# A change to a kernel

A Trainium2 kernel in raw Bass. Each change is traced through the code before it is run; then its result is given, and at the end why.

## The inputs

From the reference program:

~~~python
D_MODEL = 2048
BATCH = 1
SEQ = 256
DEPTH = 1
GRID_W = 64
CTX_LEN = 256
HEAD_DIM = 128
N_Q_HEADS = 16
N_KV_HEADS = 4
Q_PER_KV = N_Q_HEADS // N_KV_HEADS
ATTN_WIDTH = N_Q_HEADS * HEAD_DIM
KV_WIDTH = N_KV_HEADS * HEAD_DIM
N_FOURIER_GROUPS = 4
FOURIER_GROUP_DIM = 256
FOURIER_WIDTH = N_FOURIER_GROUPS * FOURIER_GROUP_DIM
N_BRANCHES = 2
Q_END = ATTN_WIDTH
K_END = Q_END + KV_WIDTH
V_END = K_END + KV_WIDTH
F_END = V_END + FOURIER_WIDTH
IN_WIDTH = F_END + N_BRANCHES * D_MODEL
D_FF = 4 * D_MODEL
N_MOD = 6
Q_BLOCK = 128
ROPE_THETA = 10000.0
ROPE_AXIS_PAIRS = HEAD_DIM // 4
EPS = 1e-6
kernel_name = 'hybrid_gqa_fnet_adaln_prefix_block'
_drawn_inputs = setup_inputs
def setup_inputs(seed: int = 0) -> dict:
    key = jax.random.key(seed)
    ks = jax.random.split(key, 17)
    def nrm(k, shape, scale):
        return jax.random.normal(k, shape, dtype=jnp.float32) * scale
    return {
        'x': nrm(ks[0], (BATCH, SEQ, D_MODEL), 1.0),
        'c': nrm(ks[1], (BATCH, D_MODEL), 1.0),
        'ctx': nrm(ks[2], (BATCH, CTX_LEN, D_MODEL), 1.0),
        'c_ctx': nrm(ks[3], (D_MODEL,), 1.0),
        'w_ada': nrm(ks[4], (DEPTH, D_MODEL, N_MOD * D_MODEL), 0.5 * D_MODEL ** -0.5),
        'b_ada': nrm(ks[5], (DEPTH, N_MOD * D_MODEL), 0.02),
        'norm1_g': 1.0 + nrm(ks[6], (DEPTH, D_MODEL), 0.02),
        'w_in': nrm(ks[7], (DEPTH, D_MODEL, IN_WIDTH), D_MODEL ** -0.5),
        'q_norm_g': 1.0 + nrm(ks[8], (DEPTH, HEAD_DIM), 0.02),
        'k_norm_g': 1.0 + nrm(ks[9], (DEPTH, HEAD_DIM), 0.02),
        'w_attn_o': nrm(ks[10], (DEPTH, ATTN_WIDTH, D_MODEL), ATTN_WIDTH ** -0.5),
        'w_fourier': nrm(ks[11], (DEPTH, FOURIER_WIDTH, D_MODEL), FOURIER_WIDTH ** -0.5),
        'w_out': nrm(ks[12], (DEPTH, D_MODEL, D_MODEL), D_MODEL ** -0.5),
        'norm2_g': 1.0 + nrm(ks[13], (DEPTH, D_MODEL), 0.02),
        'w1': nrm(ks[14], (DEPTH, D_MODEL, D_FF), D_MODEL ** -0.5),
        'w2': nrm(ks[15], (DEPTH, D_FF, D_MODEL), D_FF ** -0.5),
        'final_norm_g': 1.0 + nrm(ks[16], (D_MODEL,), 0.02),
    }
def setup_inputs(seed=0):
    import zlib
    import numpy as np
    out = dict(_drawn_inputs(seed))
    spreads = {}
    factors = {'ctx': 6.324,
     'norm1_g': 8.0,
     'q_norm_g': 8.0,
     'k_norm_g': 8.0,
     'norm2_g': 5.904,
     'final_norm_g': 2.914}
    for name, (base, spread) in spreads.items():
        noise = np.random.default_rng([zlib.crc32(name.encode()), seed]).standard_normal(out[name].shape)
        drawn = base * np.exp(spread * noise) if base else spread * noise
        out[name] = jnp.asarray(drawn.astype(out[name].dtype))
    for name, factor in factors.items():
        out[name] = (out[name] * factor).astype(out[name].dtype)
    return out
~~~

## The kernel

This version passes the check below. Parts that the changes do not touch are left out, as marked.

~~~python
from contextlib import ExitStack
import numpy as np
import concourse.bass as bass
from concourse import mybir
F32 = mybir.dt.float32
F32R = mybir.dt.float32r
ALU = mybir.AluOpType
ACT = mybir.ActivationFunctionType
AX = mybir.AxisListType
P = 128
D = 2048
T = 256
TB = T // P
KT = D // P
HD = 128
# ... lines 16 to 18 left out
DFF = 4 * D
# ... lines 20 to 23 left out
NC = 1024
HC = 512
# ... lines 26 to 28 left out
RAW = 8
# ... lines 30 to 59 left out
M2 = M1 + N1 * KT
# ... lines 61 to 97 left out
STREAM = []
# ... lines 99 to 143 left out
S2 = len(STREAM)
# ... lines 145 to 173 left out
ROWS_FIRST = (0, 2, 1, 3)
# ... lines 175 to 178 left out
NP = DFF // P // 2
PAIRS, PLAIN = [], []
# ... lines 181 to 186 left out
SEVENS = [i for i, pair in enumerate(PAIRS) if pair[2] is not None]
# ... lines 188 to 217 left out
KEYS_FROM = MISC.index(("mod", len(MODS) - 1)) + 1
# ... lines 219 to 234 left out
def block_program(nc, x, c, ctx_, c_ctx, w_ada, b_ada, norm1_g, w_in, q_norm_g, k_norm_g,
                  w_attn_o, w_fourier, w_out, norm2_g, w1, w2, final_norm_g,
                  identity, dft, rope_c, rope_s, out):
    with ExitStack() as stack:
# ... lines 239 to 241 left out
        for region, size in [("raw", RAW * NC * 4 // 1024), ("wh", 16), ("wl", 16), ("acc", 8), ("h", 32), ("x", 16), ("c", 32),
# ... lines 243 to 246 left out
        def place(name, shape, dt, region, skip=0):
            return nc.alloc_sbuf_tensor_at(name, shape, dt, offset=where[region] + skip)
# ... lines 249 to 255 left out
        raw = place("raw", [P, RAW, NC], F32, "raw")
# ... lines 257 to 300 left out
        hid = place("hid", [P, DFF // P, T], F32, "x")
        fsum = place("fsum", [P, 2, 4, T], F32, "f")
        g1row = place("g1row", [P, D], F32, "g1")
        dft_sb = place("dft_sb", [P, TB, 3 * FG], F32, "c")
        ropeC = place("ropeC", [P, TB, HD], F32, "g1", TB * 3 * FG * 4)
        ropeS = place("ropeS", [P, TB, HD], F32, "g1", TB * (3 * FG + HD) * 4)
        g2row = place("g2row", [P, D], F32, "p")
# ... lines 308 to 317 stand in the diff
        aL = place("aL", [P, 7, P], F32R, "acc", 7 * P * 4)
        res = place("res", [P, TB, D], F32, "x")
        ident = little("ident", [P, P])
        cols = little("cols", [P, P])
        th = little("th", [P, 2, KT])
        cc = little("cc", [P, KT, 2])
        mods = little("mods", [P, 2, KT, 2])
# ... lines 325 to 351 left out
        bank = [stack.enter_context(nc.psum_tensor(f"bank{i}", [P, HC], F32)) for i in range(8)]
# ... lines 353 to 366 left out
        def seven_bank(c, b):
            return 4 * (1 - c) + b
        def last_bank(i):
            n, half, t = PARTS[i]
            return bank[plain_bank(n, 2 * half + t)]
        def gate_cols(i):
            n, half, _ = PARTS[i]
            return g2row[:, n * NC + half * HC:n * NC + (half + 1) * HC]
        def sem(name):
            return stack.enter_context(nc.semaphore(name))
# ... lines 377 to 381 left out
        raw_full = [sem(f"raw_full{i}") for i in range(RAW)]
# ... lines 383 to 404 left out
        gemm_done = sem("gemm_done")
# ... lines 406 to 444 left out
        z_full = sem("z_full")
        z_free = sem("z_free")
        a_sum = sem("a_sum")
        a_hi = sem("a_hi")
        a_lo = sem("a_lo")
        t_hi = sem("t_hi")
        t_lo = sem("t_lo")
# ... lines 452 to 457 stand in the diff
        xs_rest = sem("xs_rest")
        mean_ready = sem("mean_ready")
        rs2_ready = sem("rs2_ready")
        pre_ready = sem("pre_ready")
        res_ready = [sem(f"res_ready{i}") for i in range(8)]
        block = stack.enter_context(nc.Block())
        def misc_wait_full(eng, key):
            b, n = MISC_AT[key]
            eng.wait_ge(misc_full[b], n + 1)
            return bank[b]
# ... lines 468 to 470 left out
        def wait_bank(eng, ci, last, b):
            if b < 3:
                eng.wait_ge(bank_full, 3 * ci + b + 1)
            else:
                eng.wait_ge(gemm_done, last + 1)
        @block.sync
        def _(sp):
            def slot_free(s):
                if s < RAW:
                    return
                kind, a, k = STREAM[s - RAW]
                if kind == "M" and TILES[a][0] in MODS:
                    sp.wait_ge(gemm_done, a + 1)
                elif kind == "M":
                    sp.wait_ge(wl_done, NTH[a] + 1)
                elif kind == "W":
                    sp.wait_ge(wl_done, W1 + a * KT + k + 1)
                else:
                    sp.wait_ge(mac_step, a * KT + k + 1)
            def tile_source(m):
                name, k = TILES[m]
                r = slice(k * P, (k + 1) * P)
                if name in TWO_BLOCKS:
                    w, col = {"K": (w_in, K0), "V": (w_in, V0), "S": (w_ada, 0), "C": (w_ada, D)}[name[0]]
                    q, block0 = int(name[1]), 2 * k
                    if name in MODS:
                        col += q * HC
                    else:
                        block0 += 4 * q
                    return w[block0 * P:(block0 + 2) * P, col:col + HC].rearrange("(t p) n -> p t n", p=P)
# ... lines 501 to 505 left out
            for n in range(4):
                t, source = ((xt, x), (ct, ctx_))[n // 2]
                sp.dma_start(t[:, n % 2, :], source[n % 2 * P:(n % 2 + 1) * P, :]).then_inc(tokens_in[n], 16)
            for s, (kind, a, k) in enumerate(STREAM):
                if kind == "M" and a == G1_LOAD:
                    sp.wait_ge(row_zero, 1)
                    sp.dma_start(g1row[0:1, :], b_ada[2 * D:3 * D].rearrange("(p n) -> p n", p=1)).then_inc(g1_in, 16)
                if kind == "M" and a == G2_LOAD:
                    sp.wait_ge(row_zero, 2)
                    sp.dma_start(g2row[0:1, :], b_ada[5 * D:6 * D].rearrange("(p n) -> p n", p=1)).then_inc(g2_in, 16)
                if kind == "M" and a in X_LOAD:
                    n, t = divmod(X_LOAD[a], TB)
                    sp.wait_ge(gemm_done, LAST["A1"] + 1)
                    sp.dma_start(x1[:, t, n * NC:(n + 1) * NC], x[t * P:(t + 1) * P, n * NC:(n + 1) * NC]).then_inc(xr_in, 16)
# ... lines 520 to 524 left out
                elif kind == "W":
                    half, kk = divmod(k, KT // 2)
                    col = a * NC + half * HC
                    src = w1[kk * 2 * P:(kk + 1) * 2 * P, col:col + HC].rearrange("(t p) n -> p t n", p=P)
                else:
                    src = w_ada[k * P:(k + 1) * P, ADA_COLS[a] * NC:(ADA_COLS[a] + 1) * NC]
                dst = raw[:, s % RAW, :]
                if (kind == "M" and TILES[a][0] in TWO_BLOCKS) or (kind == "W" and a):
                    dst = dst.rearrange("p (t n) -> p t n", t=2)
                sp.dma_start(dst, src).then_inc(raw_full[s % RAW], 16)
            sp.wait_ge(x1_ready, 8)
            sp.dma_start(fgrow[:], final_norm_g.partition_broadcast(P)).then_inc(fg_in, 16)
            for n in range(N2):
# ... lines 538 to 543 stand in the diff
                sp.wait_ge(res_ready[i], 1)
                sp.dma_start(out[t * P:(t + 1) * P, col:col + HC], res[:, t, col:col + HC]).then_inc(stored, 16)
            sp.wait_ge(stored, 16 * 8)
        @block.gpsimd
        def _(pool):
            nc.gpsimd.memset(cc32[:], 0.0).then_inc(const_set, 1)
            nc.gpsimd.memset(half_neg[:], -0.5).then_inc(const_set, 1)
# ... lines 551 to 554 left out
            def then(ins):
                steps[0] += 1
                ins.then_inc(pool_step, 1)
                pool.wait_ge(pool_step, steps[0])
            def rstd(result, total, mean, width, n):
                then(nc.gpsimd.tensor_scalar(mean, total, 1.0 / width, EPS, ALU.mult, ALU.add))
# ... lines 561 to 569 left out
            def zero_row(row):
                nc.gpsimd.memset(row[:], 0.0).then_inc(row_zero, 1)
            def sum_row(jc):
                row = (g1row, g2row)[jc // 2 - 2]
                pool.wait_ge(mac_step, ROW_AFTER.get(jc, 8 * KT))
                nc.gpsimd.partition_all_reduce(row[:, jc % 2 * NC:(jc % 2 + 1) * NC], acc[:, jc % 2, :], P, bass.bass_isa.ReduceOp.add)\
                    .then_inc(row_done, 1)
            for ch in range(2):
                pool.wait_ge(sqq_ready, 16 * (ch + 1))
                pool.wait_ge(rstd_ready, 2 + ch)
                then(rstd(rsq[:, ch, :], ssq[:, ch, :], msum[:], HD, 16))
                then(nc.gpsimd.tensor_scalar(qs[:, ch, :], rsq[:, ch, :], SCALE, None, ALU.mult))
                nc.gpsimd.tensor_scalar(nqs[:, ch, :], qs[:, ch, :], -1.0, None, ALU.mult).then_inc(rstd_ready, 1)
# ... lines 583 to 589 left out
                pool.wait_ge(mean1_ready, t + 1)
                pool.wait_ge(rstd_ready, 4 + t)
                nc.gpsimd.tensor_tensor(rs1[:, t:t + 1], ss1[:, t, 5:6], half_neg[:, 0:1], ALU.pow).then_inc(rstd_ready, 1)
            pool.wait_ge(h2_lo, 9)
            sum_row(6)
            sum_row(7)
            pool.wait_ge(hid_ready, 4 + 2 * (N1 - 1))
# ... lines 597 to 602 stand in the diff
                nc.gpsimd.tensor_tensor(aF[:, 2, :], hid[:, k1, 0:P], hid[:, k1, P:T], ALU.subtract)
                then(nc.gpsimd.tensor_tensor(aF[:, 1, :], aF[:, 0, :], hid[:, k1, 0:P], ALU.add))
                nc.gpsimd.tensor_tensor(aF[:, 3, :], hid[:, k2, 0:P], aF[:, 1, :], ALU.subtract).then_inc(a_sum, 1)
            for t in range(TB):
                pool.wait_ge(mean_ready, t + 1)
                nc.gpsimd.tensor_tensor(rs2[:, t:t + 1], ss2[:, t, 5:6], half_neg[:, 0:1], ALU.pow).then_inc(rs2_ready, 1)
        @block.scalar
        def _(act):
# ... lines 611 to 627 left out
            nc.scalar.activation(cols[:], b0[:, 0:P], ACT.Copy).then_inc(misc_free[MISC_AT["vec", 0][0]], 1)
# ... lines 629 to 633 left out
            def split_hi(slot_wait, s, slot, n_raw):
                act.wait_ge(raw_full[s % RAW], n_raw)
                if slot_wait is not None:
                    act.wait_ge(gemm_done, slot_wait)
                nc.scalar.activation(slot, raw[:, s % RAW, :], ACT.Copy).then_inc(wh_done, 1)
            def modulate_hi(k):
# ... lines 640 to 648 left out
                for vv, dst in enumerate((hT, cT)):
                    n = 2 * k + vv
                    act.wait_ge(h_tmp, 2 * n + 2)
                    nc.scalar.activation(dst[0][:, 2 * k:2 * k + 2, :], hmod[:, vv, :, :], ACT.Copy).then_inc(h_hi, 1)
            def evacuate(name, func, dest, banks=range(4), **kw):
                for b in banks:
                    wait_bank(act, CI[name], LAST[name], b)
                    nc.scalar.activation(dest(b), bank[b][:], func, **kw).then_inc(bank_free, 1)
            def cut(t, col):
                return lambda b: t[:, b % 2, col + b // 2 * HC:col + (b // 2 + 1) * HC]
# ... lines 659 to 668 left out
            def token_copies(m):
                for key in XTR.get(m, []):
                    if key[0] == "x":
                        b = misc_wait_full(act, key)
                        f = 2 * key[1]
                        nc.scalar.activation(xhT[:, f:f + 2, :].rearrange("p f t -> p (f t)"), b[:], ACT.Copy)\
                            .then_inc(misc_free[MISC_AT[key][0]], 1)
            def mod_row(name):
                p, m = MODS.index(name), LAST[name]
                act.wait_ge(gemm_done, m + 1)
                if p >= 2:
                    misc_wait_full(act, ("mod", p - 2))
                nc.scalar.activation(modrow[:, p % 2, :], bank[MOD_BANK[name[0]]][:], ACT.Copy)\
                    .then_inc(modrow_ready, 1)
            def post(m):
# ... lines 684 to 692 left out
                if m == FIRST["F"] + 2:
                    act.wait_ge(gemm_done, LAST[f"V{QUARTERS - 1}"] + 1)
# ... lines 695 to 703 left out
                for t in KTR.get(m, ()):
                    b = misc_wait_full(act, ("k", t))
                    nc.scalar.activation(kT[0][:, :, t * P:(t + 1) * P], b[:].rearrange("p (h t) -> p h t", h=NKV),
                                         ACT.Copy).then_inc(k_hi, 1)
                if m == LAST["F"]:
                    evacuate("F", ACT.Copy, cut(fin, 0))
# ... lines 710 to 714 left out
                if m in FOUR2:
# ... lines 716 to 720 left out
                    nc.scalar.activation(yf[:, g % 2, :, 0:NE], even, ACT.Copy).then_inc(ye_ready, 1)
                if m in FOUR_LO:
                    g = FOUR_LO[m]
                    act.wait_ge(yf_ready, g + 1)
                    nc.scalar.activation(yT[0][:, 2 * g:2 * g + 2, :], yf[:, g % 2, :, :], ACT.Copy).then_inc(hi_done, 1)
# ... lines 726 to 737 left out
                if m in QTR:
                    ch, g = QTR[m]
                    b = misc_wait_full(act, ("q", (ch, g)))
                    nc.scalar.activation(qT0[:, 2 * ch + g % 2, :, g // 2 * P:(g // 2 + 1) * P],
                                         b[:].rearrange("p (h t) -> p h t", h=4), ACT.Copy).then_inc(q_hi, 1)
                if m + 1 in GATE_ENDS:
                    gate_out(m + 1, (0, 1))
                if m in SLOTS:
                    u = SLOTS[m]
                    if u < UNITS:
                        h, t = divmod(u, TB)
                        col = 8 * t + h % 8
# ... lines 750 to 779 left out
                for ch, g in MTR.get(m, ()):
                    b = misc_wait_full(act, ("m", (ch, g)))
                    f = 8 * ch + 2 * g
                    nc.scalar.activation(mT[0][:, f:f + 2, :].rearrange("p f t -> p (f t)"), b[:], ACT.Copy, scale=0.5)\
# ... lines 784 to 795 left out
            def modulate2_hi(g):
                (t, q), cols_t = XS_KEYS[g], slice(XS_KEYS[g][0] * P, (XS_KEYS[g][0] + 1) * P)
                def high(j0, j1):
                    nc.scalar.activation(h2T[0][:, 4 * q + j0:4 * q + j1, cols_t], hmod2[:, g % 2, j0:j1, :], ACT.Copy)\
# ... lines 800 to 805 left out
            def rest_scaled(t):
                act.wait_ge(rstd_ready, 5 + t)
                nc.scalar.activation(xs[:, t, NC:D], x1[:, t, NC:D], ACT.Copy, scale=rs1[:, t:t + 1]).then_inc(xs_rest, 1)
            token_copies(-1)
            for m in range(M1):
                if m == C0_END + 1:
                    mod_row("C0")
                if m in KV_OUT and KV_OUT[m] in ("K0", "V0"):
                    name = KV_OUT[m]
                    misc_wait_freed(act, ({"K": "x", "V": "c"}[name[0]], 7))
                    evacuate(name, ACT.Copy, lambda b: {"K": kraw, "V": v}[name[0]][:, b, :])
                if m == TURN0:
                    act.wait_ge(ol_done, 4)
                for mm in SPLIT_AT.get(m, []):
                    s = STREAM_AT["M", mm]
                    split_hi(None if BEFORE[mm] is None else BEFORE[mm] + 1, s, hi_slot(mm), 16 * (s // RAW + 1))
# ... lines 822 to 825 left out
            def hi_1(i, k):
                s = W1_AT[i, k]
                split_hi(i * KT + (M1 + k - SPL + 1), s, wh[:, k % SPL, :], 16 * (s // RAW + 1))
            def hidden(g):
                act.wait_ge(hT_full, g + 1)
                nc.scalar.activation(hid[:, 2 * g:2 * g + 2, :], bank[4 + g][:].rearrange("p (f t) -> p f t", f=2),
# ... lines 832 to 836 left out
            def hi_first(k):
                m, s = M1 + k, W1_AT[0, k]
                if BEFORE[m] is None:
                    act.wait_ge(gemm_done, LAST["A1"] + 1)
                split_hi(None if BEFORE[m] is None else BEFORE[m] + 1, s, hi_slot(m), 16 * (s // RAW + 1))
# ... lines 842 to 873 left out
            def tile_hi(n, width=NC):
                s = S2 + n
                act.wait_ge(raw_full[s % RAW], 16 * (s // RAW + 1))
                act.wait_ge(gemm_done, M2 + n - SPL + 1)
                nc.scalar.activation(wh[:, n % SPL, 0:width], raw[:, s % RAW, 0:width], ACT.Copy).then_inc(wh_done, 1)
            def plain_hi(i, p, x):
                if x >= 2:
                    act.wait_ge(gemm_done, M2 + 2 * PLAIN[x - 2] + 2)
                nc.scalar.activation(hidS[0][:, x % 2, :, :], hid[:, 2 * p:2 * p + 2, :], ACT.Copy).then_inc(hs_hi, 1)
                tile_hi(2 * i)
                tile_hi(2 * i + 1)
            def seven_hi(i, p, s):
                if s == 0:
                    act.wait_ge(row_done, 4)
                else:
                    act.wait_ge(gemm_done, M2 + 2 * SEVENS[s - 1] + 2)
                nc.scalar.activation(aH[:, 4:6, :], hid[:, 2 * p:2 * p + 2, 0:P], ACT.Copy).then_inc(a_hi, 1)
# ... lines 891 to 905 stand in the diff
                if i:
                    act.wait_ge(sq2_ready, i)
                nc.scalar.activation(junk_2[:], last_part(x1, i), ACT.Square, scale=D ** -0.5,
                                     accum_out=ss2[:, t, 2 * n + half:2 * n + half + 1]).then_inc(sq2_ready, 1)
            def last_scaled(i, n_pre):
                t = PARTS[i][2]
                act.wait_ge(pre_ready, n_pre)
                nc.scalar.activation(last_part(res, i), last_part(res, i), ACT.Copy, scale=rs2[:, t:t + 1]).then_inc(res_ready[i], 1)
            for i, (ps, p, s, x) in enumerate(PAIRS):
                if s is None:
# ... lines 916 to 937 left out
        def _(dve):
            steps = [0]
            def then(ins):
                steps[0] += 1
                ins.then_inc(dve_step, 1)
                dve.wait_ge(dve_step, steps[0])
            dve.wait_ge(tanh_ready, 1)
            then(nc.vector.tensor_scalar(th[:], th[:], 1.0, 0.5, ALU.add, ALU.mult))
            nc.vector.tensor_tensor(cc[:].rearrange("p k v -> p v k"), th[:],
                                    cols[:, 0:2 * KT].rearrange("p (v k) -> p v k", v=2), ALU.mult).then_inc(cc_ready, 1)
# ... lines 948 to 950 left out
            for n in range(4):
# ... lines 952 to 956 left out
                nc.vector.tensor_scalar(t[:, n % 2, :], t[:, n % 2, :], rsx[:, n:n + 1], None, ALU.mult)\
                    .then_inc(xn_ready, 1)
            def rope_tables(which):
                pair = gq[:, which, :].rearrange("p (j two) -> p j two", two=2)
                for t in range(TB):
                    then(nc.vector.tensor_tensor(tabC[:, t, :], ropeC[:, t, :], gq[:, which, :], ALU.mult))
                    s_in = ropeS[:, t, :].rearrange("p (j two) -> p j two", two=2)
                    s_out = tabS[:, t, :].rearrange("p (j two) -> p j two", two=2)
                    for e in range(2):
                        then(nc.vector.tensor_tensor(s_out[:, :, e], s_in[:, :, e], pair[:, :, 1 - e], ALU.mult))
            def add_groups(b, p):
                parts = b[:].rearrange("p (f g r) -> p f r g", f=4, g=GROUPS)[:, :, 0:2, :]
                then(nc.vector.tensor_reduce(modsum[:, p, :, :], parts, AX.X, ALU.add))
            def mod_columns(p):
                quarter, kind = divmod(p, 2)
# ... lines 972 to 977 left out
                if kind == 1:
                    misc_wait_freed(dve, ("mod", p))
                    for vv in range(2):
                        g = cols[:, 32 + 4 * quarter:36 + 4 * quarter]
                        ins = nc.vector.scalar_tensor_tensor(gain1[:, f, vv], mods[:, 1, f, vv], 1.0, g, ALU.add, ALU.mult)
                        if vv == 0:
                            then(ins)
                    ins.then_inc(gain_ready, 1)
            def hmods(k, vv):
                src = (xhT, chT)[vv]
                misc_wait_freed(dve, (("x", "c")[vv], k))
                for j in range(2):
                    f = 2 * k + j
                    nc.vector.tensor_scalar(hmod[:, vv, j, :], src[:, f, :], gain1[:, f, vv:vv + 1],
                                            mods[:, 0, f, vv:vv + 1], ALU.mult, ALU.add).then_inc(h_tmp, 1)
            def modulated_lo(k, vv):
# ... lines 994 to 996 left out
                nc.vector.tensor_tensor(dst[1][:, 2 * k:2 * k + 2, :], hmod[:, vv, :, :],
                                        dst[0][:, 2 * k:2 * k + 2, :].bitcast(F32), ALU.subtract).then_inc(h_lo, 1)
            def first_modulation():
# ... lines 1000 to 1005 left out
                for vv in range(2):
                    nc.vector.scalar_tensor_tensor(gain1[:, f, vv], mods[:, 1, f, vv], 1.0, cols[:, 32:36], ALU.add, ALU.mult)\
# ... lines 1008 to 1012 left out
                for j in range(2):
                    half = slice(j * HC, (j + 1) * HC)
                    nc.vector.tensor_tensor(lo[:, half], raw[:, s % RAW, half], hi[:, half].bitcast(F32), ALU.subtract)\
# ... lines 1016 to 1032 left out
            def mac(j):
                jc, k = divmod(j, KT)
                s = STREAM.index(("A", jc, k))
                dve.wait_ge(raw_full[s % RAW], 16 * (s // RAW + 1))
                if k == 0:
                    if jc == 0:
                        dve.wait_ge(gemm_done, MODS_END)
# ... lines 1040 to 1044 left out
                    if jc in ROW_SUMS:
                        dve.wait_ge((g1_in, g2_in)[jc // 2 - 2], 16)
                        row = (g1row, g2row)[jc // 2 - 2]
# ... lines 1048 to 1053 left out
                else:
                    dve.wait_ge(mac_step, j)
                    nc.vector.scalar_tensor_tensor(acc[:, jc % 2, :], raw[:, s % RAW, :], cc[:, k, 0:1], acc[:, jc % 2, :],
                                                   ALU.mult, ALU.add).then_inc(mac_step, 1)
# ... lines 1058 to 1073 left out
            def post(m):
# ... lines 1075 to 1095 left out
                if m in K_ROPE:
# ... lines 1097 to 1105 left out
                    if t == 3:
                        dve.wait_ge(rstd_ready, 2)
                        for w in range(4):
                            w3 = krot[:, w, :].rearrange("p (h d) -> p h d", h=NKV)
                            nc.vector.tensor_tensor(w3, w3, rsk[:, 4 * w:4 * w + 4].unsqueeze(2).to_broadcast([P, NKV, HD]),
                                                    ALU.mult).then_inc(kn_ready, 1)
                        rope_tables(0)
                if m in FOUR2:
# ... lines 1114 to 1119 left out
                    nc.vector.tensor_tensor(y[:, :, 1:NE - 1], y[:, :, 1:NE - 1], odd, ALU.subtract).then_inc(yf_ready, 1)
                if m in FOUR_LO:
# ... lines 1122 to 1124 left out
                    nc.vector.tensor_tensor(yT[1][:, 2 * g:2 * g + 2, :], yf[:, g % 2, :, :],
                                            yT[0][:, 2 * g:2 * g + 2, :].bitcast(F32), ALU.subtract).then_inc(misc_free[MISC_AT["four2", g][0]], 1)
# ... lines 1127 to 1134 left out
                if m in SLOTS:
                    u = SLOTS[m]
                    if u < UNITS:
                        h, t = divmod(u, TB)
                        col = 8 * t + h % 8
# ... lines 1140 to 1150 left out
                if m in OL:
# ... lines 1152 to 1154 left out
                    nc.vector.tensor_tensor(oS[1][:, 4 * g:4 * g + 4, :], oT[:, 4 * g:4 * g + 4, :],
                                            oS[0][:, 4 * g:4 * g + 4, :].bitcast(F32), ALU.subtract).then_inc(ol_done, 1)
                for ch in range(2):
                    if m == LAST[f"A{ch}"]:
                        dve.wait_ge(bank_free, 4 * CI["GF1"] + 4)
                        for b in range(4):
                            wait_bank(dve, CI[f"A{ch}"], m, b)
                            part = cut(gateA, ch * NC)(b)
                            nc.vector.scalar_tensor_tensor(part, part, 1.0, bank[b][:], ALU.add, ALU.mult)\
                                .then_inc(bank_free, 1)
                    if m == LAST[f"B{ch}"]:
                        for b in range(4):
                            wait_bank(dve, CI[f"B{ch}"], m, b)
                            part = cut(gateF, ch * NC)(b)
                            nc.vector.scalar_tensor_tensor(part, part, 1.0, bank[b][:], ALU.add, ALU.mult)\
                                .then_inc(bank_free, 1)
                        for b in range(4):
                            dve.wait_ge(bank_free, 4 * CI[f"B{ch}"] + b + 1)
                            part = cut(gateA, ch * NC)(b)
                            nc.vector.tensor_tensor(part, part, cut(gateF, ch * NC)(b), ALU.add).then_inc(mid_done, 1)
# ... lines 1175 to 1190 left out
            def gate(ch, i):
                b = (ROWS_FIRST if ch else range(4))[i]
                col = ch * NC + b // 2 * HC
# ... lines 1194 to 1196 left out
                nc.vector.tensor_tensor(scr[:, i, :], bank[b][:], g1row[:, col:col + HC], ALU.mult).then_inc(bank_free, 1)
            def add(ch, i):
                part = cut(x1, ch * NC)((ROWS_FIRST if ch else range(4))[i])
                dve.wait_ge(bank_free, 4 * CI[f"O{ch}"] + i + 1)
                nc.vector.tensor_tensor(part, part, scr[:, i, :], ALU.add).then_inc(x1_ready, 1)
# ... lines 1202 to 1219 left out
            def modulate2_lo(g):
                (t, q), cols_t = XS_KEYS[g], slice(XS_KEYS[g][0] * P, (XS_KEYS[g][0] + 1) * P)
                def low(n, j0, j1):
                    dve.wait_ge(hi_done, HI_AT["xs", n])
                    nc.vector.tensor_tensor(h2T[1][:, 4 * q + j0:4 * q + j1, cols_t], hmod2[:, g % 2, j0:j1, :],
                                            h2T[0][:, 4 * q + j0:4 * q + j1, cols_t].bitcast(F32), ALU.subtract).then_inc(h2_lo, 1)
# ... lines 1226 to 1230 left out
            def transposed_lo(m):
                for t in KTR.get(m, ()):
                    b = misc_wait_full(dve, ("k", t))
                    dve.wait_ge(k_hi, t + 1)
                    part = [k[:, :, t * P:(t + 1) * P] for k in kT]
                    nc.vector.tensor_tensor(part[1], b[:].rearrange("p (h t) -> p h t", h=NKV), part[0].bitcast(F32),
                                            ALU.subtract).then_inc(misc_free[MISC_AT["k", t][0]], 1)
                if m in QTR:
# ... lines 1239 to 1242 left out
                    nc.vector.tensor_tensor(q_lo(quad)[:, :, cols_t], b[:].rearrange("p (h t) -> p h t", h=4),
                                            qT0[:, quad, :, cols_t].bitcast(F32), ALU.subtract)\
                        .then_inc(misc_free[MISC_AT["q", (ch, g)][0]], 1)
            def add_up(name):
                for b in range(4):
                    part = {"K": kraw, "V": v}[name[0]][:, b, :]
                    wait_bank(dve, CI[name], LAST[name], b)
                    dve.wait_ge(bank_free, 4 * (CI[name] - 2) + b + 1)
                    nc.vector.tensor_tensor(part, part, bank[KV_BANKS[name][b]][:], ALU.add).then_inc(bank_free, 1)
# ... lines 1252 to 1271 left out
            def relu():
                for b in range(4):
                    wait_bank(dve, CI1, M1 + KT - 1, b)
                    nc.vector.tensor_scalar(hs[:, b % 2, b // 2 * HC:(b // 2 + 1) * HC], bank[b][:], 0.0, None, ALU.max)\
                        .then_inc(bank_free, 1)
            def add_halves(i, half):
# ... lines 1278 to 1281 left out
                for f in range(4):
                    if f < 3:
                        dve.wait_ge(bank_full, i * 6 + (3 * CI1 - 3 + 3 * half + f + 1))
                    else:
                        dve.wait_ge(gemm_done, i * KT + (M1 + 8 * half + 8))
                    b = bank[4 * half + f]
# ... lines 1288 to 1335 left out
                    if k == 9:
                        add_halves(i, 0)
            def plain_lo(i, p, x):
                dve.wait_ge(hs_hi, x + 1)
                nc.vector.tensor_tensor(hidS[1][:, x % 2, :, :], hid[:, 2 * p:2 * p + 2, :],
                                        hidS[0][:, x % 2, :, :].bitcast(F32), ALU.subtract).then_inc(hs_lo, 1)
                following = PAIRS[i + 1][2] if i + 1 < len(PAIRS) else None
# ... lines 1343 to 1371 stand in the diff
                dve.wait_ge(a_hi, 3 * s + 3)
                nc.vector.tensor_tensor(aL[:, 0:4, :], aF[:], aH[:, 0:4, :].bitcast(F32), ALU.subtract).then_inc(a_lo, 1)
                for n, width in ((n1, HC), (n2, NC)):
                    dve.wait_ge(wh_done, W2 + n + 1)
                    nc.vector.tensor_tensor(wl[:, n % SPL, 0:width], raw[:, (S2 + n) % RAW, 0:width],
                                            wh[:, n % SPL, 0:width].bitcast(F32), ALU.subtract).then_inc(wl_done, 1)
# ... lines 1378 to 1394 stand in the diff
                nc.vector.tensor_tensor(scr2[:, i, :], last_bank(i)[:], gate_cols(i), ALU.mult).then_inc(z_free, 1)
            def added(i):
                part = last_part(x1, i)
                dve.wait_ge(z_free, i + 1)
                nc.vector.tensor_tensor(part, part, scr2[:, i, :], ALU.add).then_inc(x2_ready, 1)
            def gated(i):
                dve.wait_ge(z_full, i - 3)
                then(nc.vector.tensor_tensor(scr2[:, i - 4, :], last_bank(i)[:], gate_cols(i), ALU.mult))
                part = last_part(x1, i)
                nc.vector.tensor_tensor(part, part, scr2[:, i - 4, :], ALU.add).then_inc(x2_ready, 1)
# ... lines 1405 to 1410 left out
            def scaled(i):
                t = PARTS[i][2]
                nc.vector.scalar_tensor_tensor(last_part(res, i), last_part(x1, i), rs2[:, t:t + 1], scale_cols(i),
                                               ALU.mult, ALU.mult).then_inc(res_ready[i], 1)
            def prescaled(i):
                nc.vector.tensor_tensor(last_part(res, i), last_part(x1, i), scale_cols(i), ALU.mult).then_inc(pre_ready, 1)
            for i, (ps, p, s, x) in enumerate(PAIRS):
                if s is None:
# ... lines 1419 to 1423 left out
                for step in COMBINE_AT.get(p - SEVEN_AT[ps][-1], ()):
                    combine(ps, step)
                if ps == 1:
                    if p == 2:
                        dve.wait_ge(gemm_done, M2 + 2 * NP)
# ... lines 1429 to 1450 left out
            part = last_part(res, 6)
            nc.vector.tensor_scalar(part, part, rs2[:, 1:2], None, ALU.mult).then_inc(res_ready[6], 1)
        @block.tensor
        def _(pe):
            def misc_take(key):
                b, n = MISC_AT[key]
                if MISC.index(key) in range(KEYS_FROM, KEYS_FROM + 3):
# ... lines 1458 to 1460 left out
                return bank[b], misc_full[b]
            def products(b, terms, start, stop):
                for j, (a_hi, a_lo, w_hi, w_lo) in enumerate(terms):
                    first, last = start and j == 0, stop and j == len(terms) - 1
                    nc.tensor.matmul(bank[b][:], a_hi, w_hi, start=first, stop=False)
                    nc.tensor.matmul(bank[b][:], a_hi, w_lo, start=False, stop=False)
                    ins = nc.tensor.matmul(bank[b][:], a_lo, w_hi, start=False, stop=last)
                return ins
            def tile_products(a, k, slot, banks, start, stop, free=None):
                for n, b in enumerate(banks):
                    half, t = n // 2, n % 2
                    if free is not None:
# ... lines 1473 to 1476 left out
                    if n == 3:
                        ins.then_inc(gemm_done, 1)
# ... lines 1479 to 1491 left out
            def hook(m):
# ... lines 1493 to 1538 left out
                if m in QTR:
# ... lines 1540 to 1543 left out
                    for h in range(4):
                        col = half * HC + h * HD
# ... lines 1546 to 1591 left out
            for m, (name, k) in enumerate(TILES):
# ... lines 1593 to 1598 left out
                if name in MODS:
# ... lines 1600 to 1603 left out
                    pe.wait_ge(raw_full[s % RAW], 16 * (s // RAW + 1))
# ... lines 1605 to 1610 left out
                    ins.then_inc(gemm_done, 1)
                elif name in KV:
# ... lines 1613 to 1618 left out
                    for t in range(4):
# ... lines 1620 to 1635 left out
                        if t == 3:
                            ins.then_inc(gemm_done, 1)
                        elif last:
                            ins.then_inc(bank_full, 1)
                else:
# ... lines 1641 to 1646 left out
                    if name[0] == "O" and k % 2 == 0 and name == "O0":
                        misc_wait_freed(pe, ("m", divmod(k // 2, 4)))
# ... lines 1649 to 1666 left out
            for i, b in enumerate(ROWS_FIRST):
                for m in range(TURN0, M1):
# ... lines 1669 to 1672 left out
                    if i == 3:
                        ins.then_inc(gemm_done, 1)
# ... lines 1675 to 1680 left out
            for t in range(TB):
                for k in range(TURN):
# ... lines 1683 to 1689 left out
                    if t:
                        ins.then_inc(gemm_done, 1)
# ... lines 1692 to 1707 left out
            def feature_product(i, k):
# ... lines 1709 to 1730 left out
                ins.then_inc(gemm_done, 1)
# ... lines 1732 to 1742 left out
            def plain_products(i, c, x):
                pe.wait_ge(hs_lo, x + 1)
                for e in range(2):
# ... lines 1746 to 1749 left out
                    if i == NP and e == 0:
                        pe.wait_ge(combined, 1)
# ... lines 1752 to 1757 left out
                    ins.then_inc(gemm_done, 1)
            def seven_products(i, c, s):
                n1, n2 = 2 * i, 2 * i + 1
# ... lines 1761 to 1770 left out
                pe.wait_ge(t_lo, 2 * s + 2)
                pe.wait_ge(a_lo, 3 * s + 3)
                pe.wait_ge(wl_done, W2 + n1 + 1)
                extra(0, 4, wh[:, n1 % SPL, left], wl[:, n1 % SPL, left]).then_inc(gemm_done, 1)
# ... lines 1775 to 1778 left out
                pe.wait_ge(wl_done, W2 + n2 + 1)
                direct(0, 5, wh[:, n2 % SPL, left], wl[:, n2 % SPL, left])
                direct(2, 3, wh[:, n2 % SPL, right], wl[:, n2 % SPL, right]).then_inc(gemm_done, 1)
# ... lines 1782 to 1804 left out
def constants():
# ... lines 1806 to 1811 left out
    row = (n // 64).astype(np.float32)[:, None] * inv
    col = (n % 64).astype(np.float32)[:, None] * inv
# ... lines 1814 to 1840 left out
~~~

## The check

Each version is built for the chip and then run in the instruction-level simulator with its race detector on. The run must end, and the outputs must be finite and agree with the reference within bounds. A version can fail by a data race, a semaphore race, a deadlock, NaN or inf, wrong values, a read of memory that it has not written, or a refusal by the build. The simulator fills memory that was never written with NaN and refuses most reads of bytes that still belong to an earlier tile. The race detector takes semaphore waits and drains, with what follows from them, as order. Queue order serves between TensorE's matmuls and transposes, except in the row-tile case below; on another engine it does not order a compute instruction's write after an earlier compute instruction's read, whatever the distance. It also counts as data races, when nothing orders them, two engines on one PSUM bank and 32-partition quadrant, reads included; two matmuls from different row tiles of one tiling mode into one bank and quadrant; and two Pool instructions in which different Q7 cores both read or both write the same 16 partitions, the cores being counted from each operand's start partition. A wait on an engine's compute instruction covers its earlier compute instructions. Most reads of SBUF or PSUM bytes last written under another tensor's name are refused, padding included.

## Change 1, to the kernel above

~~~diff
--- before.py
+++ after.py
@@ -308,10 +308,12 @@
         fgrow = place("fgrow", [P, D], F32, "g1")
         lastH = place("lastH", [P, 4, NC], F32R, "c")
         lastL = place("lastL", [P, 4, NC], F32R, "c", 16384)
-        tF = place("tF", [P, 4, HC], F32, "h")
+        tF = place("tF", [P, 2, HC], F32, "h", 4096)
         tH = place("tH", [P, 4, HC], F32R, "h", 8192)
         tL = place("tL", [P, 4, HC], F32R, "h", 16384)
         scr2 = place("scr2", [P, 4, HC], F32, "h", 24576)
+        comb = place("comb", [P, 4, HC], F32, "h", 16384)
+        tS = [place("tS0", [P, 2, HC], F32, "h"), place("tS1", [P, 2, HC], F32, "f", 4096)]
         aF = place("aF", [P, 4, P], F32, "f")
         junk_2 = place("junk_2", [P, HC], F32, "f", 2048)
         aH = place("aH", [P, 7, P], F32R, "acc")
@@ -452,6 +454,8 @@
         p1_copied = sem("p1_copied")
         combined = sem("combined")
         t_sum = sem("t_sum")
+        t_first = [sem(f"t_first{j}") for j in range(2)]
+        t_acc = [sem(f"t_acc{j}") for j in range(2)]
         x2_ready = sem("x2_ready")
         sq2_ready = sem("sq2_ready")
         mean1_ready = sem("mean1_ready")
@@ -538,6 +542,17 @@
                 col, k = divmod(n, DFF // P)
                 sp.wait_ge(wl_done, W2 + n - RAW + 1)
                 sp.dma_start(raw[:, (S2 + n) % RAW, :], w2[k * P:(k + 1) * P, col * NC:(col + 1) * NC]).then_inc(raw_full[(S2 + n) % RAW], 16)
+                i, e = divmod(n - RAW + 7, 2)
+                if e == 0 and i in SEVENS:
+                    s = SEVENS.index(i)
+                    c, p = divmod(i, NP)
+                    if s == 0:
+                        sp.wait_ge(gemm_done, M2)
+                    if s >= 2:
+                        sp.wait_ge(t_lo, 2 * s - 2)
+                        sp.wait_ge(t_sum, s - 1)
+                    for j in range(2):
+                        sp.dma_start(tS[s % 2][:, j, :], w2[2 * p * P:(2 * p + 1) * P, c * NC + HC:(c + 1) * NC]).then_inc(t_first[s % 2], 16)
             for i in STORES:
                 n, half, t = PARTS[i]
                 col = n * NC + half * HC
@@ -597,6 +612,10 @@
             for i in SEVENS:
                 _, p, s, _ = PAIRS[i]
                 k1, k2 = 2 * p, 2 * p + 1
+                pool.wait_ge(t_first[s % 2], 32 * (s // 2 + 1))
+                row, col = 2 * p * P, i // NP * NC
+                nc.gpsimd.dma_start(tS[s % 2][:, 0, :], w2[row:row + P, col:col + HC], accum_op=ALU.add).then_inc(t_acc[s % 2], 16)
+                nc.gpsimd.dma_start(tS[s % 2][:, 1, :], w2[row + P:row + 2 * P, col + HC:col + NC], accum_op=ALU.add).then_inc(t_acc[s % 2], 16)
                 if s:
                     pool.wait_ge(a_lo, 3 * s)
                 then(nc.gpsimd.tensor_tensor(aF[:, 0, :], hid[:, k2, P:T], hid[:, k1, P:T], ALU.subtract))
@@ -891,15 +910,16 @@
                 nc.scalar.activation(aH[:, 6, :], hid[:, 2 * p + 1, P:T], ACT.Copy).then_inc(a_hi, 1)
                 act.wait_ge(a_sum, s + 1)
                 nc.scalar.activation(aH[:, 0:4, :], aF[:], ACT.Copy).then_inc(a_hi, 1)
-                for j in range(2):
-                    act.wait_ge(t_sum, 2 * s + j + 1)
-                    nc.scalar.activation(tH[:, 2 * j:2 * j + 2, :], tF[:, 2 * j:2 * j + 2, :], ACT.Copy).then_inc(t_hi, 1)
+                act.wait_ge(t_acc[s % 2], 32 * (s // 2 + 1))
+                nc.scalar.activation(tH[:, 0:2, :], tS[s % 2][:], ACT.Copy).then_inc(t_hi, 1)
+                act.wait_ge(t_sum, s + 1)
+                nc.scalar.activation(tH[:, 2:4, :], tF[:], ACT.Copy).then_inc(t_hi, 1)
                 tile_hi(2 * i, HC)
                 tile_hi(2 * i + 1)
             def copy_p1(c):
                 act.wait_ge(gemm_done, M2 + 2 * SEVENS[SEVENS_TO[c] - 1] + 2)
                 act.wait_ge(t_lo, 2 * SEVENS_TO[c])
-                nc.scalar.activation(tF[:, 0, :], bank[seven_bank(c, 0)][:], ACT.Copy).then_inc(p1_copied, 1)
+                nc.scalar.activation(comb[:, 0, :], bank[seven_bank(c, 0)][:], ACT.Copy).then_inc(p1_copied, 1)
             def last_square(i):
                 n, half, t = PARTS[i]
                 act.wait_ge(x2_ready, i + 1)
@@ -1343,29 +1363,25 @@
                 for e in range(2):
                     n = 2 * i + e
                     split_lo(W2 + n + 1, S2 + n, wh[:, n % SPL, :], wl[:, n % SPL, :])
-                    if following is not None:
-                        block_sums(i + 1, following, e)
-            def block_sums(i, s, step):
-                n1, n2 = 2 * i, 2 * i + 1
-                r1, r2 = raw[:, (S2 + n1) % RAW, :], raw[:, (S2 + n2) % RAW, :]
-                if step == 0:
-                    dve.wait_ge(raw_full[(S2 + n1) % RAW], 16 * ((S2 + n1) // RAW + 1))
-                    dve.wait_ge(raw_full[(S2 + n2) % RAW], 16 * ((S2 + n2) // RAW + 1))
-                    if s:
-                        dve.wait_ge(t_hi, 2 * s)
-                    nc.vector.tensor_tensor(tF[:, 0, :], r1[:, 0:HC], r1[:, HC:NC], ALU.add)
-                    nc.vector.tensor_tensor(tF[:, 1, :], r1[:, HC:NC], r2[:, HC:NC], ALU.add).then_inc(t_sum, 1)
-                else:
-                    dve.wait_ge(t_sum, 2 * s + 1)
-                    then(nc.vector.tensor_tensor(tF[:, 2, :], tF[:, 0, :], r2[:, HC:NC], ALU.add))
-                    nc.vector.tensor_tensor(tF[:, 3, :], tF[:, 2, :], r2[:, 0:HC], ALU.add).then_inc(t_sum, 1)
+                if following is not None:
+                    block_sums(i + 1, following)
+            def block_sums(i, s):
+                n2 = 2 * i + 1
+                r2 = raw[:, (S2 + n2) % RAW, :]
+                dve.wait_ge(raw_full[(S2 + n2) % RAW], 16 * ((S2 + n2) // RAW + 1))
+                dve.wait_ge(t_acc[s % 2], 32 * (s // 2 + 1))
+                if s:
+                    dve.wait_ge(t_hi, 2 * s)
+                then(nc.vector.tensor_tensor(tF[:, 0, :], tS[s % 2][:, 0, :], r2[:, HC:NC], ALU.add))
+                nc.vector.tensor_tensor(tF[:, 1, :], tF[:, 0, :], r2[:, 0:HC], ALU.add).then_inc(t_sum, 1)
             def seven_lo(i, p, s):
                 n1, n2 = 2 * i, 2 * i + 1
                 for j in range(2):
                     dve.wait_ge(t_hi, 2 * s + j + 1)
-                    dve.wait_ge(t_sum, 2 * s + j + 1)
+                    if j:
+                        dve.wait_ge(t_sum, s + 1)
                     part = slice(2 * j, 2 * j + 2)
-                    nc.vector.tensor_tensor(tL[:, part, :], tF[:, part, :], tH[:, part, :].bitcast(F32), ALU.subtract).then_inc(t_lo, 1)
+                    nc.vector.tensor_tensor(tL[:, part, :], (tS[s % 2], tF)[j][:], tH[:, part, :].bitcast(F32), ALU.subtract).then_inc(t_lo, 1)
                 dve.wait_ge(a_hi, 3 * s + 2)
                 for part, src in ((slice(4, 6), hid[:, 2 * p:2 * p + 2, 0:P]), (slice(6, 7), hid[:, 2 * p + 1:2 * p + 2, P:T])):
                     nc.vector.tensor_tensor(aL[:, part, :], src, aH[:, part, :].bitcast(F32), ALU.subtract).then_inc(a_lo, 1)
@@ -1378,17 +1394,17 @@
             def combine(c, step):
                 if step == "first":
                     dve.wait_ge(p1_copied, c + 1)
-                    then(nc.vector.tensor_tensor(tF[:, 1, :], tF[:, 0, :], bank[seven_bank(c, 1)][:], ALU.subtract))
-                    then(nc.vector.tensor_tensor(tF[:, 2, :], tF[:, 1, :], bank[seven_bank(c, 2)][:], ALU.add))
+                    then(nc.vector.tensor_tensor(comb[:, 1, :], comb[:, 0, :], bank[seven_bank(c, 1)][:], ALU.subtract))
+                    then(nc.vector.tensor_tensor(comb[:, 2, :], comb[:, 1, :], bank[seven_bank(c, 2)][:], ALU.add))
                 elif step == "second":
-                    then(nc.vector.tensor_tensor(tF[:, 1, :], tF[:, 1, :], bank[seven_bank(c, 3)][:], ALU.add))
-                    nc.vector.tensor_tensor(tF[:, 3, :], tF[:, 2, :], bank[seven_bank(c, 3)][:], ALU.add).then_inc(combined, 1)
+                    then(nc.vector.tensor_tensor(comb[:, 1, :], comb[:, 1, :], bank[seven_bank(c, 3)][:], ALU.add))
+                    nc.vector.tensor_tensor(comb[:, 3, :], comb[:, 2, :], bank[seven_bank(c, 3)][:], ALU.add).then_inc(combined, 1)
                 else:
                     if c == 0 and step == 0:
                         dve.wait_ge(row_done, 4)
                     dve.wait_ge(combined, c + 1)
                     i = PARTS.index((c, step // 2, step % 2))
-                    then(nc.vector.tensor_tensor(scr2[:, step, :], tF[:, step, :], gate_cols(i), ALU.mult))
+                    then(nc.vector.tensor_tensor(scr2[:, step, :], comb[:, step, :], gate_cols(i), ALU.mult))
                     part = last_part(x1, i)
                     then(nc.vector.tensor_tensor(part, part, scr2[:, step, :], ALU.add if step < 2 else ALU.subtract))
             def taken(i):
~~~

### Trace

1. Diff in order.
   - Placement: `tF` shrinks to two rows at h+4096..8192. `comb` takes h+16384..24576, the bytes of `tL`. `tS0` takes h+0..4096 and `tS1` takes f+4096..8192.
   - Semaphores: two `t_first` and two `t_acc` are added.
   - SP: two loads per seven go into `tS[s % 2]`.
   - Pool: two accumulating DMAs per seven.
   - ACT: `tH[0:2]` now comes from `tS`, `tH[2:4]` from `tF`, and `copy_p1` writes `comb`.
   - DVE: `block_sums` makes two sums instead of four and runs once per seven. `seven_lo` reads `tS` or `tF`. `combine` works in `comb`.

2. Layout of h. `tS0` 0..4096, `tF` 4096..8192, `tH` 8192..16384, `tL` 16384..24576, `scr2` 24576..32768. These fill the 32 KiB exactly, and only `comb` on `tL` overlaps. In f, `aF` is 0..2048, `junk_2` 2048..4096 and `tS1` 4096..8192. `fsum` is 2*4*256*4 = 8192 bytes in f, so `tS1` stays within the room already used there.

3. Are the sums the same? The old rows were r1L+r1R, r1R+r2R, row0+r2R and row2+r2L. SP puts `w2[2pP:(2p+1)P, c*NC+HC:(c+1)*NC]`, which is r1R, into both rows of `tS`. Pool adds `w2[row:row+P, col:col+HC]`, r1L, to row 0 and `w2[row+P:row+2P, col+HC:col+NC]`, r2R, to row 1. DVE makes `tF[0]` = row0+r2R and `tF[1]` = `tF[0]`+r2L. All four agree. At i=33, c=1 and p=1, SP gives rows 256..384 and columns 1536..2048, Pool gives col 1024, and the raw tile k=2 covers the same rows.

4. Does SP reach every seven? `divmod(n - RAW + 7, 2)` is `divmod(n - 1, 2)`. n=0 gives (-1, 1), skipped. n=1 gives i=0, n=65 gives i=32, and n=127 gives i=63. Each pair has its turn right after its second raw tile, and s rises with i.

5. Are the DMA types legal? The first two are plain HWDGE loads. The accumulating ones are issued from GpSimd, where the Trainium skill's DMA page requires accumulation to be (SWDGE only). Both sides are F32, so there is no cast. That page also warns that an accumulate beside another access of the same bytes loses writes. Pool waits for `t_first` at 32*(s//2+1), the full count of both loads. The two accumulates write different rows. For s=0 the wait is 32, for s=3 it is 64 on `t_first[1]`. The warning is met.

6. Can another round's increments meet those waits? For s=2 SP first waits `t_lo` 2 and `t_sum` 1. `t_lo` 2 follows DVE's wait on `t_hi`, which follows ACT's wait on `t_acc[0]` at 32, which follows Pool's wait on `t_first[0]` at 32. `t_sum` 1 follows DVE's own `t_acc` wait. So each waiter on the slot has passed before the next 32 increments start, on both semaphores.

7. Reuse of `tS[s % 2]`. Readers of s-2 are ACT (`tH`), DVE `block_sums` and DVE `seven_lo` with j=0. The last is `t_lo` number 2(s-2)+1, and SP waits for 2s-2, one more. ACT's read is behind the `t_hi` wait of that `t_lo`, and `block_sums` behind `t_sum` s-1. Nothing remains open.

8. The first writes over old data. At s=0 SP waits `gemm_done` M2, so PE is through with the first MLP product. What else used h+0..4096 is in left-out placement lines. For `tS1`, s=1 inherits that wait plus `wl_done` W2+2i-6. With i at 4 or more this reaches into the second product's splits, so it covers DVE's earlier work, including its `fsum` use if that comes first in its queue. The lists giving `SEVENS`, and the `fsum` accesses, are left out, so this cannot be fully closed and remains a residual risk.

9. `tF` reuse. `block_sums` for s writes `tF[0]` after DVE's read in `seven_lo` of s-1, and queue order on DVE does not order that pair. ACT's reads are closed by `dve.wait_ge(t_hi, 2 * s)`. For DVE's own read the chain is `wh_done` of the preceding plain pair, back to ACT's `gemm_done` wait, back to PE's `pe.wait_ge(t_lo, 2 * s + 2)`. The wh region of 16 KiB suggests SPL=4, if each slot is 4 KiB. The new write comes after the second tile's split, whose ACT wait is `gemm_done` M2+2(i-1)+1-4+1 = M2+2i-4. For a previous seven at i-3, M2+2(i-3)+1 = M2+2i-5 is enough. The old step 0 stood after the first tile, with M2+2i-5, just enough. At spacing 2 neither would be enough, but the old `tF[0]` write against the old j=0 read needed the same chain, and that version passed. The order is therefore no weaker than before. PE's wait covers j=1 too.

10. Inside `block_sums` the second add reads `tF[0]` after `then`, so it is closed. In `seven_lo`, j=1 waits `t_sum` s+1, matching one increment per seven. ACT uses the same s+1. No old 2s+j+1 count remains in the shown code.

11. Raw slot: `block_sums` still reads r2, and SP reloads only after the seven's `wl_done`, a later DVE instruction. The dropped r1 wait is repeated for ACT in `tile_hi`, and DVE's split follows `wh_done`.

12. Could the new waits form a cycle? DVE at plain pair i-1 needs `t_acc` of s, which needs Pool past seven s-1. Pool there waits `a_lo` 3(s-1), finished in seven s-2. Its adds release ACT, not the reverse. SP needs `wl_done` through pair i-4 and `t_lo` of s-2, at or before pair i-4 when the spacing is two or more. For s=0 SP stops for `gemm_done` M2, whose raw tiles were queued before. Pool also needs the last `hid_ready`, which belongs to the first MLP product. Whether DVE has any part of that after the first plain pairs is in unseen lines. Nothing printed closes a cycle.

13. `comb` over `tL`. `copy_p1` waits `gemm_done` of the column's last seven and `t_lo` 2*SEVENS_TO[c], so PE's reads and DVE's writes of `tL` are over. DVE then waits `p1_copied` before writing `comb[1]` and `comb[2]`. Is `comb` still needed when column 1 writes `tL`? The old `tF` was overwritten even sooner, by `block_sums` before that `seven_lo`, so every column-0 combine step precedes it, and each read of `comb` ends in `then`. Every row is written as `comb` before its read: 0 by ACT, 1 and 2 in "first", 3 in "second". `tL` is likewise rewritten before PE reads it. PSUM operands are one per instruction, as before.

14. Weighing. The arithmetic, counts, slot reuse and overlay all close. The riskiest new access is SP's load into `tS1` over the old `fsum` bytes, held by `sp.wait_ge(gemm_done, M2)` and the `wl_done` wait before it. The `tS` reuse is closed by `sp.wait_ge(t_lo, 2 * s - 2)` and `sp.wait_ge(t_sum, s - 1)`. The forecast is a pass, with a race on f as the main alternative.

Verdict before the run: it passes the check (chance of passing: 78 in 100).

### Result

The version passed the check. It also gave the right result on a Trainium2 chip.

## Why change 1 passed

A near version failed with a semaphore race:

~~~text
SemaphoreRace: SP (I-1253) increments semaphore 192:t_first from 32 to 48 and is not ordered after Pool (I-1610)'s wait for it >= 32, which can be met by SP (I-1239) (incremented it to 16), SP (I-1240) (incremented it to 32) and also by SP (I-1240) (incremented it to 32) and this update: on hardware the wait may pass after either.
~~~

From that version to this one:

~~~diff
--- before.py
+++ after.py
@@ -455,6 +455,6 @@
         combined = sem("combined")
         t_sum = sem("t_sum")
-        t_first = sem("t_first")
-        t_acc = sem("t_acc")
+        t_first = [sem(f"t_first{j}") for j in range(2)]
+        t_acc = [sem(f"t_acc{j}") for j in range(2)]
         x2_ready = sem("x2_ready")
         sq2_ready = sem("sq2_ready")
@@ -553,5 +553,5 @@
                         sp.wait_ge(t_sum, s - 1)
                     for j in range(2):
-                        sp.dma_start(tS[s % 2][:, j, :], w2[2 * p * P:(2 * p + 1) * P, c * NC + HC:(c + 1) * NC]).then_inc(t_first, 16)
+                        sp.dma_start(tS[s % 2][:, j, :], w2[2 * p * P:(2 * p + 1) * P, c * NC + HC:(c + 1) * NC]).then_inc(t_first[s % 2], 16)
             for i in STORES:
                 n, half, t = PARTS[i]
@@ -613,8 +613,8 @@
                 _, p, s, _ = PAIRS[i]
                 k1, k2 = 2 * p, 2 * p + 1
-                pool.wait_ge(t_first, 32 * (s + 1))
+                pool.wait_ge(t_first[s % 2], 32 * (s // 2 + 1))
                 row, col = 2 * p * P, i // NP * NC
-                nc.gpsimd.dma_start(tS[s % 2][:, 0, :], w2[row:row + P, col:col + HC], accum_op=ALU.add).then_inc(t_acc, 16)
-                nc.gpsimd.dma_start(tS[s % 2][:, 1, :], w2[row + P:row + 2 * P, col + HC:col + NC], accum_op=ALU.add).then_inc(t_acc, 16)
+                nc.gpsimd.dma_start(tS[s % 2][:, 0, :], w2[row:row + P, col:col + HC], accum_op=ALU.add).then_inc(t_acc[s % 2], 16)
+                nc.gpsimd.dma_start(tS[s % 2][:, 1, :], w2[row + P:row + 2 * P, col + HC:col + NC], accum_op=ALU.add).then_inc(t_acc[s % 2], 16)
                 if s:
                     pool.wait_ge(a_lo, 3 * s)
@@ -911,5 +911,5 @@
                 act.wait_ge(a_sum, s + 1)
                 nc.scalar.activation(aH[:, 0:4, :], aF[:], ACT.Copy).then_inc(a_hi, 1)
-                act.wait_ge(t_acc, 32 * (s + 1))
+                act.wait_ge(t_acc[s % 2], 32 * (s // 2 + 1))
                 nc.scalar.activation(tH[:, 0:2, :], tS[s % 2][:], ACT.Copy).then_inc(t_hi, 1)
                 act.wait_ge(t_sum, s + 1)
@@ -1370,5 +1370,5 @@
                 r2 = raw[:, (S2 + n2) % RAW, :]
                 dve.wait_ge(raw_full[(S2 + n2) % RAW], 16 * ((S2 + n2) // RAW + 1))
-                dve.wait_ge(t_acc, 32 * (s + 1))
+                dve.wait_ge(t_acc[s % 2], 32 * (s // 2 + 1))
                 if s:
                     dve.wait_ge(t_hi, 2 * s)
~~~

The two `tS` buffers are filled by loads that run up to one seven ahead of their consumers, so the easiest thing to break is the count that says a buffer is full. In the near version both buffers shared one `t_first`. SP's loads for s=1 have no `t_lo` or `t_sum` wait (that guard starts at `if s >= 2`), so the increment from 32 to 48 is ordered neither after Pool's wait for 32 nor after the increments that this wait counts, and the message names the result: the wait can be met by the first two loads, or with the third one's increment counted in.

Here `.then_inc(t_first[s % 2], 16)` with `pool.wait_ge(t_first[s % 2], 32 * (s // 2 + 1))` sends s=1 to another semaphore. The next increments of the same one belong to s+2, and SP issues those only after `sp.wait_ge(t_lo, 2 * s - 2)` and `sp.wait_ge(t_sum, s - 1)`. Taken at s+2, these values follow the `t_acc` waits of round s in ACT and DVE, which follow Pool's `t_first` wait. `t_acc` is split likewise. The rule is in the message; the DMA page's "One semaphore per in-flight slot, not one per stream" states the same for the chip.

The trace in hindsight. The forecast was right. Step 6 decided it: it follows round s=2 back through `t_lo`, `t_hi`, `t_acc` and `t_first`, the order that the near version lacked for s=1.

Step 12's "SP needs `wl_done` through pair i-4" holds: at n=2i+1, SP has waited `wl_done` for W2+2i+1-8+1 = W2+2i-6, which is tiles through 2i-7, the second tile of pair i-4. Step 13 is false in one detail, "each read of `comb` ends in `then`": the read of `comb[:, 2, :]` in "second" ends in `.then_inc(combined, 1)`, and `dve.wait_ge(combined, c + 1)` in the later steps closes it, so its conclusion stands.

Step 8 rested on left-out `fsum` and `SEVENS` lines, step 9 on a guessed SPL=4 and on the older version, step 12 on unseen DVE lines. The pass settles these doubts for the checker, and the right result on a chip agrees.

To carry over. When loads for two alternating buffers run ahead of their consumer, check that each buffer has its own semaphore and that the next increment of that semaphore is ordered after every wait of the buffer's previous round, or after the increments that the wait counts.
